# A change to a kernel

A Trainium2 kernel in raw Bass. Each change is traced through the code before it is run; then its result is given, and at the end why.

## The inputs

From the reference program:

~~~python
D_MODEL = 1024
BATCH = 1
SEQ = 256
DEPTH = 2
HEAD_DIM = 64
A_HEADS = D_MODEL // 256
A_VDIM = 2 * HEAD_DIM
A_QK_WIDTH = A_HEADS * 2 * HEAD_DIM
A_V_WIDTH = A_HEADS * A_VDIM
B_HEADS = D_MODEL // 128
B_WIDTH = B_HEADS * HEAD_DIM
IN_WIDTH = 2 * A_QK_WIDTH + A_V_WIDTH + 3 * B_WIDTH
MIX_WIDTH = A_V_WIDTH + B_WIDTH
D_FF = 2816
GRID_W = 64
NA_ROWS = 8
NA_COLS = 16
POOL_WINDOWS = (2, 4, 8, 16)
POOL_GROUPS = 4
POOL_GROUP_DIM = D_MODEL // POOL_GROUPS
ROPE_THETA = 10000.0
Q_BLOCK = 128
EPS = 1e-6
N_MOD = 9
N_EVEN = (DEPTH + 1) // 2
N_ODD = DEPTH // 2
NEG_INF = -1e30
kernel_name = "hybrid_diffattn_natten_pool_macaron_adaln"
_drawn_inputs = setup_inputs
def setup_inputs(seed: int = 0) -> dict:
    key = jax.random.key(seed)
    ks = jax.random.split(key, 17)
    def nrm(k, shape, s):
        return jax.random.normal(k, shape, jnp.float32) * s
    return {
        "x": nrm(ks[0], (BATCH, SEQ, D_MODEL), 1.0),
        "c": nrm(ks[1], (BATCH, D_MODEL), 1.0),
        "ada_w": nrm(ks[2], (DEPTH, D_MODEL, N_MOD * D_MODEL), 0.02),
        "ada_b": nrm(ks[3], (DEPTH, N_MOD * D_MODEL), 0.02),
        "norm_g": 1.0 + nrm(ks[4], (DEPTH, 3, D_MODEL), 0.02),
        "ff_w13": nrm(ks[5], (DEPTH, 2, D_MODEL, 2 * D_FF), D_MODEL ** -0.5),
        "ff_w2": nrm(ks[6], (DEPTH, 2, D_FF, D_MODEL), D_FF ** -0.5),
        "w_in": nrm(ks[7], (N_EVEN, D_MODEL, IN_WIDTH), D_MODEL ** -0.5),
        "w_out": nrm(ks[8], (N_EVEN, MIX_WIDTH, D_MODEL), MIX_WIDTH ** -0.5),
        "a_qk_norm": 1.0 + nrm(ks[9], (N_EVEN, 2, HEAD_DIM), 0.02),
        "a_lambda": nrm(ks[10], (N_EVEN, 4, HEAD_DIM), 0.1),
        "a_subln": 1.0 + nrm(ks[11], (N_EVEN, A_VDIM), 0.02),
        "b_qk_norm": 1.0 + nrm(ks[12], (N_EVEN, 2, HEAD_DIM), 0.02),
        "b_rpb": nrm(ks[13], (N_EVEN, B_HEADS, 2 * NA_ROWS - 1, 2 * NA_COLS - 1), 0.1),
        "pool_w": nrm(ks[14], (N_ODD, POOL_GROUPS, POOL_GROUP_DIM, POOL_GROUP_DIM), POOL_GROUP_DIM ** -0.5),
        "pool_b": nrm(ks[15], (N_ODD, D_MODEL), 0.02),
        "pool_scale": 1.0 + nrm(ks[16], (N_ODD, D_MODEL), 0.1),
    }
def setup_inputs(seed=0):
    import zlib
    import numpy as np
    out = dict(_drawn_inputs(seed))
    spreads = {}
    factors = {'norm_g': 5.25,
     'a_qk_norm': 8.0,
     'a_lambda': 4.857,
     'a_subln': 35.273,
     'b_qk_norm': 8.0,
     'b_rpb': 25.105,
     'pool_b': 54.131,
     'pool_scale': 3.188}
    for name, (base, spread) in spreads.items():
        noise = np.random.default_rng([zlib.crc32(name.encode()), seed]).standard_normal(out[name].shape)
        drawn = base * np.exp(spread * noise) if base else spread * noise
        out[name] = __import__('jax').numpy.asarray(drawn.astype(out[name].dtype))
    for name, factor in factors.items():
        out[name] = (out[name] * factor).astype(out[name].dtype)
    return out
~~~

## The kernel

This version passes the check below. Parts that the changes do not touch are left out, as marked.

~~~python
import math
from contextlib import ExitStack
import numpy as np
import concourse.bass as bass
from concourse import mybir
P = 128
D = 1024
SEQ = 256
TT = SEQ // P
KT = D // P
DFF = 2816
NC = DFF // P
NMOD = 9
HD = 64
A_HEADS = 4
B_HEADS = 8
GRID_W = 64
ROWS = SEQ // GRID_W
# ... lines 19 to 28 left out
AX = mybir.AxisListType
FFN_PAIR = [0, 19, 30, 42]
WIN_PAIR, WOUT_PAIR, POOL_PAIR = 11, 17, 41
# ... lines 32 to 34 left out
PAIRS = NC // 2
GATES = [NMOD * (s // 3) + 3 * (s % 3) + 2 for s in range(6)]
MOD_BANK = 6
FFN_MODS = [2, 8, 13]
H32 = [0, 8, 16, 24, 32, 40]
HLO = [0, 8, 24, 32, 40, 48]
RS_AT = [0, 2, 9, 11, 13, 15]
# ... lines 42 to 48 stand in the diff
    return 4 + 2 * ((PAIRS * f + p) % 2)
# ... lines 50 to 56 stand in the diff
    return tp_head(head) + 1
def mirrored(src):
# ... lines 59 to 64 stand in the diff
                  a_lambda, a_subln, b_qk_normT, b_rpb, pool_w, pool_b, pool_scale,
                  rope_cs, pool_avg, identity, exchange, out):
    ctx = ExitStack()
    with ctx:
        def sb(name, shape, dt=F32):
            return ctx.enter_context(nc.sbuf_tensor(name, shape, dt))
        def sem(name):
            return ctx.enter_context(nc.semaphore(name))
# ... lines 73 to 79 left out
        acc = sb("acc", [P, D])
        x = sb("x", [P, TT, D])
        xn = sb("xn", [P, TT, D])
        hT_hi = sb("hT_hi", [P, KT, SEQ], F32R)
        hT_lo = sb("hT_lo", [P, KT, SEQ], F32R)
        gate = sb("gate", [P, D])
        s_buf = sb("s_buf", [P, 2, SEQ])
        u_buf = sb("u_buf", [P, 2, SEQ])
        u_hi = sb("u_hi", [P, 2, SEQ], F32R)
        u_lo = sb("u_lo", [P, 2, SEQ], F32R)
        arena = sb("arena", [P, 12288])
        bias = arena[:, 0:4096].rearrange("p (t h r c) -> p t h r c", t=TT, h=B_HEADS, r=ROWS)
        qkT = arena[:, 4096:6144].rearrange("p (b n) -> p b n", b=8)
        h32 = qkT
        v_sb = arena[:, 6144:8192].rearrange("p (t n) -> p t n", t=TT)
        mix = arena[:, 8192:10240].rearrange("p (t n) -> p t n", t=TT)
        pooled = arena[:, 0:2048].rearrange("p (j n) -> p j n", j=KT)
        avg = arena[:, 2048:4096].rearrange("p (w t n) -> p w t n", w=4, t=TT)
        pool_gate = mix[:, 0, :]
        e_buf = arena[:, 10240:12288].rearrange("p (s t n) -> p s t n", s=4, t=TT)
# ... lines 100 to 105 left out
        ident = sb("ident", [P, P])
# ... lines 107 to 117 left out
        nmx = sb("nmx", [P, 16, TT])
# ... lines 119 to 121 left out
        ps = ctx.enter_context(nc.psum_tensor("ps", [P, 8, 512], F32))
        first_ada = [raw13[:, 2 + m, :].rearrange("p (a n) -> p a n", a=2) for m in range(2)]
        first_ada += [arena[:, c:c + 2 * D].rearrange("p (a n) -> p a n", a=2) for c in (0, 2 * D, 6 * D, 8 * D)]
        def acc_of(g):
            return xn[:, 0, :] if g in (1, 3, 5, 9, 11, 14, 16) else acc[:, :]
        diag_buf = arena[:, 4096:5120]
        ptT = [s_buf, u_buf]
        raw13_in = [sem(f"raw13_in{i}") for i in range(4)]
        raw2_in = [sem(f"raw2_in{i}") for i in range(2)]
        first_in = [sem(f"first_in{i}") for i in range(6)]
        ada_in = [sem(f"ada_in{i}") for i in range(ADA_RING)]
        hi13_done, lo13_done, unit_used = sem("hi13_done"), sem("lo13_done"), sem("unit_used")
        hi2_done, lo2_done, w2_used = sem("hi2_done"), sem("lo2_done"), sem("w2_used")
        y0_done, y1_half = sem("y0_done"), sem("y1_half")
        x_half = sem("x_half")
        silu_done, u_done = sem("silu_done"), sem("u_done")
        uhi_done, ulo_done = sem("uhi_done"), sem("ulo_done")
        ada_used, mod_ps, mod_red, mod_done = sem("ada_used"), sem("mod_ps"), sem("mod_red"), sem("mod_done")
        diag_done, gate_ps, gate_ready = sem("diag_done"), sem("gate_ps"), sem("gate_ready")
        x_tmp, x_done = sem("x_tmp"), sem("x_done")
        ss_done, rstd_tmp, rstd_done, xn_done = sem("ss_done"), sem("rstd_tmp"), sem("rstd_done"), sem("xn_done")
        xT_done, acol_done = sem("xT_done"), sem("acol_done")
        h32_done, hhi_done, hlo_done = sem("h32_done"), sem("hhi_done"), sem("hlo_done")
        ident_in, adab_in = sem("ident_in"), sem("adab_in")
        small_in, x_in_sem, cond_done = sem("small_in"), sem("x_in_sem"), sem("cond_done")
        setup_done, half_set, bias_in, bias_done = sem("setup_done"), sem("half_set"), sem("bias_in"), sem("bias_done")
        lam_done, setup_step = sem("lam_done"), sem("setup_step")
# ... lines 149 to 155 stand in the diff
        osq_done, ored_done, omul_done, mix_done = sem("osq_done"), sem("ored_done"), sem("omul_done"), sem("mix_done")
        pool_in, avg_in, pool_step = sem("pool_in"), sem("avg_in"), sem("pool_step")
        pool_ps, pooled_done, diff_done = sem("pool_ps"), sem("pooled_done"), sem("diff_done")
        out_sem = sem("out_sem")
        def raw13_count(n):
            return 32 * (n // 4 + 1)
        w13_v = [ff_w13[f // 2, f % 2].rearrange("(k p) n -> p k n", p=P) for f in range(4)]
# ... lines 163 to 174 left out
        def _(sp):
            def load_piece(n, srcs):
                if n >= 4:
                    sp.wait_ge(lo13_done, n - 3)
                for m in range(2):
                    rows, cols = srcs[m].shape[1:]
                    c0 = m * rows * cols
                    sp.dma_start(raw13[:, n % 4, c0:c0 + rows * cols].rearrange("p (k c) -> p k c", c=cols), srcs[m]
# ... lines 183 to 193 left out
            def load_wout(v):
                for half in range(2):
                    load_piece(2 * (WOUT_PAIR + v) + half,
# ... lines 197 to 213 left out
            sp.dma_start(ident[:, :], identity).then_inc(ident_in, 16)
# ... lines 215 to 230 left out
            for f in range(4):
# ... lines 232 to 244 left out
                if f == 0:
                    load_win(1)
                    for t in range(TT):
                        for half in range(2):
                            rq = 2 * t + half
                            for rk in range(ROWS):
                                off = (rk - rq + NA_ROWS - 1) * (2 * NA_COLS - 1) + NA_COLS - GRID_W
                                src = bass.AP(tensor=b_rpb.tensor, offset=off,
                                              ap=[[1, GRID_W], [(2 * NA_ROWS - 1) * (2 * NA_COLS - 1), B_HEADS],
                                                  [1, GRID_W]])
                                sp.dma_start(bias[half * 64:half * 64 + 64, t, :, rk, :], src).then_inc(bias_in, 16)
# ... lines 256 to 270 left out
        def _(pool):
# ... lines 272 to 313 left out
            for t in range(TT):
                for half in range(2):
                    rows = slice(half * 64, half * 64 + 64)
                    low = bias[rows, t, :, :, 0:48].rearrange("p h r c -> p (h r) c")
                    high = bias[rows, t, :, :, 16:64].rearrange("p h r c -> p (h r) c")
                    nc.gpsimd.affine_select(out=low, in_=low, compare_op=ALU.is_ge, fill=NEG,
                                            base=NA_COLS // 2 - (GRID_W - 1),
                                            pattern=[[0, 32], [1, 48]], channel_multiplier=1).then_inc(bias_done, 1)
                    step[0] += 1
                    pool.wait_ge(bias_done, step[0])
                    nc.gpsimd.affine_select(out=high, in_=high, compare_op=ALU.is_ge, fill=NEG,
                                            base=NA_COLS // 2 - 1 - NA_COLS + (GRID_W - 1),
                                            pattern=[[0, 32], [-1, 48]], channel_multiplier=-1).then_inc(bias_done, 1)
                    step[0] += 1
                    pool.wait_ge(bias_done, step[0])
# ... lines 329 to 337 left out
            for n, src in enumerate((pool_b, pool_scale)):
                if n == 0:
                    pool.wait_ge(x_done, 2 * TT)
                pool.dma_start(v_sb[:, n, :], row_bcast(src, D)).then_inc(pool_in, 16)
# ... lines 342 to 345 left out
        def _(act):
            def split_hi(n):
                act.wait_ge(raw13_in[n % 4], raw13_count(n))
                if n >= 2:
                    act.wait_ge(unit_used, n - 1)
                src, (hi, _) = unit_src(n)
                nc.scalar.activation(hi, src, ACT.Copy).then_inc(hi13_done, 1)
            def norm_squares(s, halves=0):
                for t in range(TT):
                    if t == 1 and halves:
                        for m in range(2):
# ... lines 357 to 361 left out
                            ins = nc.scalar.activation(xn[:, 1, c], x[:, 1, c], ACT.Square, scale=D ** -0.5,
                                                       accum_out=ss[:, 1 + m:2 + m])
                        ins.then_inc(ss_done, 1)
# ... lines 365 to 399 left out
            def ffn(f):
                Q0, n0 = NC * f, 2 * FFN_PAIR[f]
# ... lines 402 to 436 left out
            split_hi(1)
# ... lines 438 to 440 left out
            def win_evac(w):
                seg = WIN_SEGS[w]
                for t in range(TT):
# ... lines 444 to 453 left out
                    if seg == "qb" and t == 0:
                        act.wait_ge(tp_fill, 4)
                    nc.scalar.activation(dst, ps[:, 4 + t, :], ACT.Copy).then_inc(win_out, 1)
            tp = [0]
            def tp_evac(dst, scale=1.0, mirror=False):
                tp[0] += 1
                act.wait_ge(tp_fill, tp[0])
                src = ps[:, (tp[0] - 1) % 2, :]
                if mirror:
                    src, dst = mirrored(src), dst.rearrange("p (g n) -> p g n", n=GRID_W)
                nc.scalar.activation(dst, src, ACT.Copy, scale=scale).then_inc(tp_out, 1)
            def qk_evac(ab, part):
                if ab == 1 and part == 0:
                    act.wait_ge(bnorm_done, 1)
                    act.wait_ge(score_done, 2 * A_HEADS)
                for b in (2 * part, 2 * part + 1):
                    tp_evac(qkT[:, 2 * b:2 * b + 2, :].rearrange("p b n -> p (b n)"),
                            1.0 if ab == 0 else bnorm[:, part:part + 1], mirror=ab == 1 and part == 0)
            def squares(n):
                act.wait_ge(win_out, (2, 4, 10, 12)[n])
                if n:
                    act.wait_ge(qred_done, n)
                c0 = (n % 2) * 512
                nc.scalar.activation(gate[:, :].rearrange("p (t n) -> p t n", t=TT), xn[:, :, c0:c0 + 512], ACT.Square
# ... lines 478 to 487 stand in the diff
                if k >= 2:
                    act.wait_ge(pv_done, k - 1)
                tp_evac(ptT[k % 2][:, :, :].rearrange("p a n -> p (a n)"))
            n0 = 2 * WIN_PAIR
            for w in range(12):
                h = w - 9
                if w in (8, 9):
# ... lines 495 to 497 left out
                if h >= 1:
                    weights_evac(h - 1)
                if w >= 1:
                    split_hi(n0 + w + 1)
# ... lines 502 to 509 left out
                    squares(2)
                if h >= 0:
                    exps(2 * h)
                    exps(2 * h + 1)
            win_evac(5)
            squares(3)
            weights_evac(2)
            exps(6)
# ... lines 518 to 523 stand in the diff
                nc.scalar.activation(mix[:, t, 0:512], ps[:, 2 + t, :], ACT.Square).then_inc(osq_done, 1)
            def b_output(m):
# ... lines 526 to 542 stand in the diff
            for n in (36, 37, 38):
                split_hi(n)
            norm_squares(2)
            split_hi(39)
            norm_out(2)
            ffn(1)
            norm_squares(3, halves=2)
            norm_out(3)
# ... lines 551 to 554 left out
            for j in range(KT):
                act.wait_ge(pool_ps, j // 2 + 1)
                nc.scalar.activation(pooled[:, j, :], ps[:, POOL_BANK[j // 2], (j % 2) * 256:(j % 2) * 256 + 256],
                                     ACT.Identity, bias=modc[:, g4, j:j + 1], scale=acol[:, 4, j:j + 1]
                                     ).then_inc(pooled_done, 1)
            split_hi(2 * FFN_PAIR[3])
            norm_squares(5)
            split_hi(2 * FFN_PAIR[3] + 1)
# ... lines 563 to 565 left out
        def _(dve):
            V = nc.vector
            def split_lo(n, part=None):
                dve.wait_ge(hi13_done, n + 1)
                src, (hi, lo) = unit_src(n)
                if part is not None:
                    half = src.shape[1] // 2
                    src, hi, lo = (v[:, part * half:(part + 1) * half] for v in (src, hi, lo))
                ins = V.tensor_tensor(lo, src, hi.bitcast(F32), ALU.subtract)
                if part != 0:
                    ins.then_inc(lo13_done, 1)
# ... lines 577 to 591 left out
            def ada_tile(g, j):
# ... lines 593 to 602 left out
                if j == 0:
# ... lines 604 to 609 left out
                    V.tensor_scalar(dst, w, cond[:, 0:1], None, ALU.mult).then_inc(ada_used, 1)
# ... lines 611 to 614 left out
            def mod_out(g, bank=MOD_BANK):
                dve.wait_ge(mod_ps, g + 1)
                V.tensor_reduce(mraw[:, 0, :], ps[:, bank:bank + 2, :].rearrange("p b (k n) -> p (b k) n", n=P),
                                AX.X, ALU.add).then_inc(mod_red, 1)
# ... lines 619 to 621 left out
            def diag(g, k, scale, dst=diag_buf):
                dve.wait_ge(mod_done, g + 1)
                if k >= 1:
                    dve.wait_ge(gate_ps, k)
                for j in range(KT):
                    V.tensor_scalar(dst[:, j * P:(j + 1) * P], ident[:, :], modc[:, g, j:j + 1], scale,
                                    ALU.mult, ALU.mult).then_inc(diag_done, 1)
# ... lines 629 to 654 left out
            def norm_scale(s, tiles=range(TT)):
                for t in tiles:
                    dve.wait_ge(rstd_done, RS_AT[s] + t + 1)
                    V.tensor_scalar(xn[:, t, :], x[:, t, :], rstd[:, t:t + 1], None, ALU.mult).then_inc(xn_done, 1)
            def split_h(j, src=h32, n=2):
                h, hi, lo = (v[:, j:j + n, :].rearrange("p j n -> p (j n)") for v in (src, hT_hi, hT_lo))
                V.tensor_copy(hi, h).then_inc(hhi_done, 1)
                hhi_n[0] += 1
                dve.wait_ge(hhi_done, hhi_n[0])
                V.tensor_tensor(lo, h, hi.bitcast(F32), ALU.subtract).then_inc(hlo_done, n)
# ... lines 665 to 677 left out
            def ffn(f):
                Q0, n0 = NC * f, 2 * FFN_PAIR[f]
                for p in range(PAIRS):
                    last = p == PAIRS - 1
                    tiles = f < 3 and not last
# ... lines 683 to 711 left out
            def mixer_setup():
                V.tensor_scalar(bnorm[:, 0:1], bnorm[:, 0:1], SCALE, None, ALU.mult).then_inc(bnorm_done, 1)
                V.tensor_scalar(gnorm[:, 0, :], gnorm[:, 0, :], SCALE, None, ALU.mult).then_inc(setup_step, 1)
# ... lines 715 to 721 left out
                V.tensor_scalar(subln[:, :], subln[:, :], 1.0 - LAM0, None, ALU.mult).then_inc(setup_step, 1)
                V.tensor_tensor(lamb[:, 0:4:2, :], lamb[:, 0:4:2, :], lamb[:, 1:4:2, :], ALU.mult).then_inc(setup_step, 1)
                dve.wait_ge(setup_step, 7)
                V.tensor_reduce(lam[:, 0:2], lamb[:, 0:4:2, :], AX.X, ALU.add).then_inc(lam_done, 1)
# ... lines 726 to 734 left out
            split_lo(0)
# ... lines 736 to 739 left out
            split_lo(1)
# ... lines 741 to 744 left out
            def qk_sums(n):
                dve.wait_ge(sq_done, n + 1)
                V.tensor_reduce(ss[:, 16 * (n % 2):16 * (n % 2) + 16], gate[:, :].rearrange("p (g d) -> p g d", d=HD),
                                AX.X, ALU.add).then_inc(qred_done, 1)
            def qk_scale(n):
                dve.wait_ge(rstd_done, RS_AT[1] + 2 + n + 1)
                rs = rstd[:, 16 * (n % 2):16 * (n % 2) + 16].rearrange("p (t h) -> p t h", t=TT)
                for t in range(TT):
                    qk = xn[:, t, (n % 2) * 512:(n % 2) * 512 + 512].rearrange("p (h d) -> p h d", d=HD)
                    V.tensor_tensor(qk, qk, rs[:, t, :].unsqueeze(2).to_broadcast([P, 8, HD]), ALU.mult
                                    ).then_inc(qk_done if n >= 2 else qk_step, 1)
            def qk_tables(n, cs):
                dve.wait_ge(qk_step, 6 * n + 2)
                for t in range(TT):
                    qk = xn[:, t, n * 512:n * 512 + 512].rearrange("p (h d) -> p h d", d=HD)
                    V.tensor_tensor(mix[:, cs, t * 512:t * 512 + 512].rearrange("p (h d) -> p h d", d=HD), qk,
                                    rope_g[:, cs, t, n, :].unsqueeze(1).to_broadcast([P, 8, HD]), ALU.mult
                                    ).then_inc(qk_step, 1)
            def qk_rotate(n):
                dve.wait_ge(qk_step, 6 * n + 6)
                qk = xn[:, :, n * 512:n * 512 + 512].rearrange("p t (h d) -> p t h d", d=HD)
                xc, xs = (mix[:, cs, :].rearrange("p (t h d) -> p t h d", t=TT, d=HD) for cs in range(2))
                V.tensor_tensor(qk[:, :, :, 0:32], xc[:, :, :, 0:32], xs[:, :, :, 32:64], ALU.subtract
                                ).then_inc(qk_done, 1)
                V.tensor_tensor(qk[:, :, :, 32:64], xs[:, :, :, 0:32], xc[:, :, :, 32:64], ALU.add
# ... lines 770 to 787 stand in the diff
                dve.wait_ge(erec_done, 2 * h + 1)
                V.tensor_scalar(erec[:, 2 * h + 1, :], erec[:, 2 * h + 1, :], lam[:, 0:1], None, ALU.mult
                                ).then_inc(erec_done, 1)
                dve.wait_ge(erec_done, 2 * h + 2)
                a, b = (2 * h) % 4, (2 * h + 1) % 4
                for t in range(TT):
                    V.tensor_scalar(e_buf[:, b, t, :], e_buf[:, b, t, :], erec[:, 2 * h + 1, t:t + 1], None, ALU.mult
                                    ).then_inc(comb_tmp, 1)
                for t in range(TT):
                    dve.wait_ge(comb_tmp, 2 * h + t + 1)
                    V.scalar_tensor_tensor(e_buf[:, a, t, :], e_buf[:, a, t, :], erec[:, 2 * h, t:t + 1],
                                           e_buf[:, b, t, :], ALU.mult, ALU.add).then_inc(comb_done, 1)
            n0 = 2 * WIN_PAIR
            for w in range(12):
                h = w - 9
                if h >= 0:
                    row_max(2 * h)
                    row_max(2 * h + 1)
# ... lines 806 to 808 left out
                if w >= 1:
                    split_lo(n0 + w + 1)
# ... lines 811 to 813 left out
                if w == 3:
# ... lines 815 to 818 left out
                    V.tensor_scalar(lam[:, 0:1], lam[:, 0:1], -LAM0, None, ALU.add).then_inc(lam_done, 1)
# ... lines 820 to 824 left out
                    mod_out(7)
                    qk_tables(0, 0)
                if w == 6:
                    qk_tables(0, 1)
                    qk_rotate(0)
                if w == 7:
                    qk_scale(1)
# ... lines 832 to 837 stand in the diff
                    qk_scale(2)
            row_max(6)
            row_max(7)
# ... lines 841 to 847 stand in the diff
                                ALU.add).then_inc(ored_done, 1)
            def a_scale(t):
                dve.wait_ge(rstd_done, RS_AT[1] + 2 + 4 + 1)
                m = mix[:, t, 0:512].rearrange("p (h d) -> p h d", d=P)
                V.tensor_tensor(m, ps[:, 2 + t, :].rearrange("p (h d) -> p h d", d=P),
                                rstd[:, 4 * t:4 * t + 4].unsqueeze(2).to_broadcast([P, 4, P]), ALU.mult
                                ).then_inc(omul_done, 1)
                dve.wait_ge(omul_done, t + 1)
                V.tensor_tensor(m, m, subln[:, :].unsqueeze(1).to_broadcast([P, 4, P]), ALU.mult
                                ).then_inc(mix_done, 1)
            def normalise(b):
                u = 2 * A_HEADS + b
                dve.wait_ge(exp_done, 2 * (u + 1))
                V.reciprocal(erec[:, u, :], esum[:, u, :]).then_inc(erec_done, 1)
                dve.wait_ge(erec_done, 2 * A_HEADS + b + 1)
                for t in range(TT):
                    V.tensor_scalar(e_buf[:, u % 4, t, :], e_buf[:, u % 4, t, :], erec[:, u, t:t + 1], None, ALU.mult
                                    ).then_inc(en_done, 1)
            def b_output(m):
                dve.wait_ge(mixb_hi, m + 1)
                hi, lo = (v[:, 4 + 2 * m:6 + 2 * m, :].rearrange("p j (g n) -> p (j g) n", n=GRID_W)
                          for v in (hT_hi, hT_lo))
# ... lines 870 to 887 stand in the diff
                split_lo(n)
            make_acol(2)
            residual(2, unit_used, 2 * WOUT_PAIR + 4)
            norm(2, 2 * FFN_PAIR[1])
            split_lo(2 * FFN_PAIR[1] + 1)
            ffn(1)
            make_acol(3)
# ... lines 895 to 900 left out
            split_lo(2 * POOL_PAIR + 1)
            dve.wait_ge(pool_in, 32)
            dve.wait_ge(gate_ready, 5)
            V.tensor_tensor(gate[:, :], pool_gate, v_sb[:, 1, :], ALU.mult).then_inc(pool_step, 1)
            for j2 in range(KT // 2):
# ... lines 906 to 910 left out
                split_h(2 * j2, pooled)
# ... lines 912 to 915 left out
            split_lo(2 * FFN_PAIR[3] + 1)
# ... lines 917 to 919 left out
        def _(pe):
            mm = nc.tensor.matmul
            def norm(s):
                for t in range(TT):
                    pe.wait_ge(xn_done, 2 * s + t + 1)
                    for j in range(KT):
                        c0 = (j % 2) * 256 + t * P
                        ins = nc.tensor.transpose(ps[:, norm_bank(s, j), c0:c0 + P], xn[:, t, j * P:(j + 1) * P],
                                                  ident[:, :])
                        if t == TT - 1 and j % 2:
                            ins.then_inc(xT_done, 1)
            def three(out, pairs, first, last, shared=False):
                for m, (a, b) in enumerate(pairs):
                    ins = mm(out, a, b, start=first and m == 0, stop=last and m == len(pairs) - 1,
                             skip_group_check=shared)
                return ins
            def w13(f, p, half):
                n = 2 * (FFN_PAIR[f] + p) + half
                pe.wait_ge(lo13_done, n + 1)
                for kk in range(4):
                    k = 4 * half + kk
                    if p == 0:
                        pe.wait_ge(hlo_done, HLO[SUB_OF_FFN[f]] + k + 1)
                    hh, hl = hT_hi[:, k, :], hT_lo[:, k, :]
                    for ab in range(2):
                        for q in range(2):
# ... lines 946 to 948 left out
                            ins = three(dst, ((wh, hh), (wh, hl), (wl, hh)), k == 0 and q == 0, k == KT - 1, shared=True)
                ins.then_inc(unit_used, 1)
            def w2_last(Q):
                p = Q % 2
                uh, ul = u_hi[:, p, P:2 * P], u_lo[:, p, P:2 * P]
                for h in range(2):
                    wh, wl = hi2[:, p, h * 512:h * 512 + 512], lo2[:, p, h * 512:h * 512 + 512]
                    for m, (a, b) in enumerate(((uh, wh), (uh, wl), (ul, wh))):
                        ins = mm(ps[:, 2 + h, :], a, b, start=False, stop=m == 2)
                    ins.then_inc(w2_used if h else y1_half, 1)
            def w2(Q, tiles=range(TT), last=False, done=w2_used):
                first = Q % NC == 0
# ... lines 961 to 963 left out
                for t in tiles:
# ... lines 965 to 969 left out
                    for h in range(2):
                        wh = hi2[:, p, h * 512:h * 512 + 512]
                        ins = mm(ps[:, 2 * t + h, :], ul, wh, start=False, stop=last)
                if done is not None:
                    ins.then_inc(done, 1)
            def mod_sum(g, bank=MOD_BANK):
                pe.wait_ge(ada_used, KT * (g + 1))
                for j in range(KT):
                    c0 = (j % 4) * P
                    ins = nc.tensor.transpose(ps[:, bank + j // 4, c0:c0 + P], acc_of(g)[:, j * P:(j + 1) * P],
                                              ident[:, :])
                ins.then_inc(mod_ps, 1)
            def gate_row(k, bank=MOD_BANK, src=diag_buf):
                pe.wait_ge(diag_done, KT * (k + 1))
                for h in range(2):
                    ins = mm(ps[:, bank + h, :], ones[:, :], src[:, h * 512:h * 512 + 512], start=True, stop=True)
                ins.then_inc(gate_ps, 1)
# ... lines 987 to 1027 left out
            def proj(n, out_of, tiles=range(TT), hs=None, by_k=False, start=False, stop=False, done=True, t0_done=None):
                pe.wait_ge(lo13_done, n + 1)
                order = [(t, kk) for kk in range(4) for t in tiles] if by_k else [(t, kk) for t in tiles for kk in range(4)]
                for t, kk in order:
                    k = 4 * (n % 2) + kk
                    if hs is not None:
                        pe.wait_ge(hlo_done, hs + k + 1)
                    if start and kk == 0 and n % 2 == 0 and n >= 2 * WIN_PAIR + 2 and n < 2 * WOUT_PAIR:
                        pe.wait_ge(win_out, n - 2 * WIN_PAIR - 2 + t + 1)
                    tok = slice(t * P, (t + 1) * P)
                    hh, hl = hT_hi[:, k, tok], hT_lo[:, k, tok]
                    wh, wl = (v[:, n % 2, kk * 512:kk * 512 + 512] for v in (hi13, lo13))
                    ins = three(out_of(t), ((hh, wh), (hh, wl), (hl, wh)), start and kk == 0, stop and kk == 3)
                    if t0_done is not None and kk == 3:
                        ins.then_inc(t0_done, 1)
                        t0_done = None
                if done:
                    ins.then_inc(unit_used, 1)
            def wout_ps(v):
                return lambda t: ps[:, MIX_Y_BANK[t] + v, :]
            tp = [0]
            def tp_bank():
                n = tp[0]
                if n >= 2:
                    pe.wait_ge(tp_out, n - 1)
                tp[0] += 1
                return n % 2
            def qk_transpose(ab, part):
                pe.wait_ge(qk_done, 4 * ab + 2 * part + 2)
                for b2 in (2 * part, 2 * part + 1):
                    bank = tp_bank()
                    for b in range(2):
                        for t in range(TT):
                            blk = 2 * b2 + b
                            ins = nc.tensor.transpose(ps[:, bank, b * 256 + t * P:b * 256 + t * P + P],
                                                      xn[:, t, blk * P:(blk + 1) * P], ident[:, :])
# ... lines 1064 to 1078 stand in the diff
                if k < A_HEADS:
                    pe.wait_ge(comb_done, 2 * (k + 1))
                    slot = (2 * k) % 4
                else:
                    u = 2 * A_HEADS + k - A_HEADS
                    pe.wait_ge(en_done, 2 * (k - A_HEADS + 1))
                    slot = u % 4
                for kt in range(2):
                    for t in range(TT):
                        ins = nc.tensor.transpose(ps[:, bank, kt * 256 + t * P:kt * 256 + t * P + P],
                                                  e_buf[:, slot, t, kt * P:(kt + 1) * P], ident[:, :])
                ins.then_inc(tp_fill, 1)
            def values(k):
                pe.wait_ge(tp_out, tp_head(k) + 1)
                if k == 0:
                    pe.wait_ge(win_out, 6)
                if k == A_HEADS:
                    pe.wait_ge(win_out, 8)
                    pe.wait_ge(omul_done, 2)
                if k < A_HEADS:
                    for t in range(TT):
                        for kt in range(2):
                            ins = mm(ps[:, 2 + t, k * P:(k + 1) * P], ptT[k % 2][:, kt, t * P:(t + 1) * P],
                                     v_sb[:, kt, k * P:(k + 1) * P], start=kt == 0, stop=kt == 1)
                else:
                    b = k - A_HEADS
                    rows = slice((b % 2) * HD, (b % 2) * HD + HD)
                    dst = ps[rows, 2 + b // 4, (b // 2 % 2) * 256:(b // 2 % 2) * 256 + 256]
                    for kt in range(2):
                        ins = mm(dst, v_sb[:, kt, 512 + b * HD:512 + (b + 1) * HD], ptT[k % 2][:, kt, :],
                                 start=kt == 0, stop=kt == 1)
                ins.then_inc(pv_done, 1)
            n0 = 2 * WIN_PAIR
            for w in range(12):
# ... lines 1113 to 1115 left out
                if h >= 0:
                    scores(2 * h, 4)
                    scores(2 * h + 1, 4)
                proj(n0 + w, lambda t: ps[:, 4 + t, :], hs=HLO[1] if w < 2 else None, by_k=w < 2,
# ... lines 1120 to 1124 left out
                if h >= 0:
                    weights_transpose(h)
                if h >= 1:
                    values(h - 1)
            scores(6, 4)
            scores(7, 4)
            values(2)
            qk_transpose(1, 0)
# ... lines 1133 to 1161 stand in the diff
            norm(2)
            ffn(1)
            norm(3)
            pe.wait_ge(mod_red, 13)
            ffn(2)
            norm(4)
            pe.wait_ge(avg_in, 16)
            for j in range(KT):
                for kt in range(TT):
                    t0 = kt * (P - max(WINDOWS) // 2)
                    c0 = (j % 2) * 256
                    ins = mm(ps[:, POOL_BANK[j // 2], c0 + t0:c0 + SEQ], xn[:, kt, j * P:(j + 1) * P],
                             avg[:, j // 2, kt, t0:], start=kt == 0, stop=kt == 1)
                if j % 2:
                    ins.then_inc(pool_ps, 1)
            for g in range(4):
# ... lines 1178 to 1182 left out
                for t in range(TT):
                    mm(ps[:, 2 * t + g // 2, (g % 2) * 256:(g % 2) * 256 + 256], ident[:, :],
                       v_sb[:, 0, g * 256:(g + 1) * 256], start=True, stop=False)
                pe.wait_ge(hlo_done, HLO[4] + 2 * g + 2)
                for t in range(TT):
                    for kk in range(2):
                        k = 2 * g + kk
                        tok = slice(t * P, (t + 1) * P)
# ... lines 1191 to 1193 left out
                        dst = ps[:, 2 * t + g // 2, (g % 2) * 256:(g % 2) * 256 + 256]
                        ins = three(dst, ((hh, wh), (hh, wl), (hl, wh)), False, kk == 1)
                    if g == 3 and t == 0:
                        ins.then_inc(y0_done, 1)
                if g % 2:
                    ins.then_inc(unit_used, 1)
# ... lines 1200 to 1235 left out
~~~

## The check

Each version is built for the chip and then run in the instruction-level simulator with its race detector on. The run must end, and the outputs must be finite and agree with the reference within bounds. A version can fail by a data race, a semaphore race, a deadlock, NaN or inf, wrong values, a read of memory that it has not written, or a refusal by the build. The simulator fills memory that was never written with NaN and refuses most reads of bytes that still belong to an earlier tile.

## Change 1, to the kernel above

~~~diff
--- before.py
+++ after.py
@@ -42,7 +42,7 @@
 POOL_BANK = [2, 3, 6, 7]
 WIN_COLS = [0, 1, 2, 5, 3, 4]
 WIN_SEGS = ("qa", "ka", "va", "vb", "qb", "kb")
-TP_MIX = (16, 18)
+TP_MIX = (18, 19)
 def norm_bank(s, j):
     return ([0, 1, 2, 3], [6, 7, 0, 1], [0, 1, 4, 5], [6, 7, 0, 1], [5, 0, 1, 4], [4, 5, 0, 1])[s][j // 2]
 def pair_bank(f, p):
@@ -50,7 +50,7 @@
 def spare_bank(f, p):
     return 4 + 2 * ((PAIRS * f + p + 1) % 2)
 def tp_head(k):
-    return 4 + k + sum(k >= first for first in (3, 3, 4, 4, 8, 9))
+    return 4 + k + sum(k >= first for first in (3, 3, 4, 4, 10, 10))
 def slot_free(u):
     before = u - 4
     head = before // 2 if before < 2 * A_HEADS else before - 2 * A_HEADS + A_HEADS
@@ -59,6 +59,10 @@
     rows, (step, n) = src.ap[0], src.ap[1]
     return bass.AP(tensor=src.tensor, offset=src.offset + step * (GRID_W - 1),
                    ap=[rows, [step * GRID_W, n // GRID_W], [-step, GRID_W]])
+def score_bank(u):
+    if u < 2 * A_HEADS:
+        return 6 + u % 2
+    return 6 - 2 * (u // 2 % 2) + u % 2
 def row_bcast(src, n):
     return bass.AP(tensor=src.tensor, offset=src.offset, ap=[[0, P], [1, n]])
 def build_program(nc, x_in, c_col, ada_w, ada_bT, norm_gT, ff_w13, ff_w2, w_in, w_out, a_qk_norm,
@@ -149,7 +153,7 @@
         win_out, seg_ps = sem("win_out"), sem("seg_ps")
         sq_done, qred_done, qk_step, qk_done = sem("sq_done"), sem("qred_done"), sem("qk_step"), sem("qk_done")
         tp_fill, tp_out = sem("tp_fill"), sem("tp_out")
-        score_done, nmx_tmp, nmx_done, exp_done = sem("score_done"), sem("nmx_tmp"), sem("nmx_done"), sem("exp_done")
+        score_done, nmx_done, exp_done = sem("score_done"), sem("nmx_done"), sem("exp_done")
         biased = sem("biased")
         bnorm_done, en_done, mixb_hi = sem("bnorm_done"), sem("en_done"), sem("mixb_hi")
         erec_done, comb_tmp, comb_done, pv_done = sem("erec_done"), sem("comb_tmp"), sem("comb_done"), sem("pv_done")
@@ -478,10 +482,10 @@
                                      ).then_inc(sq_done, 1)
             def exps(u):
                 act.wait_ge(nmx_done, u + 1)
-                if 4 <= u < 2 * A_HEADS:
+                if u >= 4 and u < 2 * A_HEADS:
                     act.wait_ge(tp_fill, slot_free(u))
                 for t in range(TT):
-                    src = ps[:, 6 + u % 2, t * 256:t * 256 + 256] if u < 2 * A_HEADS else e_buf[:, u % 4, t, :]
+                    src = ps[:, score_bank(u), t * 256:t * 256 + 256] if u < 2 * A_HEADS else e_buf[:, u % 4, t, :]
                     nc.scalar.activation(e_buf[:, u % 4, t, :], src, ACT.Exp,
                                          bias=nmx[:, u, t:t + 1], accum_out=esum[:, u, t:t + 1]).then_inc(exp_done, 1)
             def weights_evac(k):
@@ -518,6 +522,7 @@
             exps(7)
             qk_evac(1, 0)
             weights_evac(3)
+            split_hi(n0 + 13)
             qk_evac(1, 1)
             act.wait_ge(pv_done, A_HEADS)
             for t in range(TT):
@@ -526,17 +531,20 @@
                 act.wait_ge(pv_done, A_HEADS + 4 * m + 4)
                 nc.scalar.activation(hT_hi[:, 4 + 2 * m:6 + 2 * m, :].rearrange("p j (g n) -> p (j g) n", n=GRID_W),
                                      mirrored(ps[:, 2 + m, :]), ACT.Copy).then_inc(mixb_hi, 1)
-            for b in range(B_HEADS + 2):
-                if b < B_HEADS:
-                    exps(8 + b)
-                if b >= 2:
-                    weights_evac(2 + b)
-                if b == 3:
-                    split_hi(n0 + 13)
-                if b in (5, 6):
-                    tp_evac(gate[:, (b - 5) * 512:(b - 5) * 512 + 512])
-                if b == 8:
-                    b_output(0)
+            for b in range(4):
+                exps(8 + b)
+            for b in (4, 6):
+                weights_evac(b)
+                weights_evac(b + 1)
+                exps(8 + b)
+                exps(9 + b)
+            weights_evac(8)
+            weights_evac(9)
+            for m in range(2):
+                tp_evac(gate[:, m * 512:m * 512 + 512])
+            b_output(0)
+            weights_evac(10)
+            weights_evac(11)
             b_output(1)
             act.wait_ge(hlo_done, HLO[1] + 8 + 4)
             gate_copy(1)
@@ -770,18 +778,17 @@
                                 ).then_inc(qk_done, 1)
             def row_max(u):
                 dve.wait_ge(score_done, u + 1)
-                scores = ps[:, 6 + u % 2, :].rearrange("p (t n) -> p t n", t=TT)
-                if u >= 2 * A_HEADS:
-                    dve.wait_ge(bias_done, 8)
-                    dve.wait_ge(tp_fill, slot_free(u))
-                    V.tensor_tensor(e_buf[:, u % 4, :, :], scores,
-                                    bias[:, :, u - 2 * A_HEADS, :, :].rearrange("p t r c -> p t (r c)"), ALU.add
-                                    ).then_inc(biased, 1)
-                    scores = e_buf[:, u % 4, :, :]
-                    dve.wait_ge(biased, u - 2 * A_HEADS + 1)
-                V.tensor_reduce(nmx[:, u, :], scores, AX.X, ALU.max).then_inc(nmx_tmp, 1)
-                dve.wait_ge(nmx_tmp, u + 1)
-                V.tensor_scalar(nmx[:, u, :], nmx[:, u, :], -1.0, None, ALU.mult).then_inc(nmx_done, 1)
+                V.tensor_reduce(nmx[:, u, :], ps[:, score_bank(u), :].rearrange("p (t n) -> p t n", t=TT), AX.X, ALU.max,
+                                negate=True).then_inc(nmx_done, 1)
+            def biased_max(u):
+                v = u - 2 * A_HEADS
+                dve.wait_ge(score_done, 2 * A_HEADS + v // 2 + 1)
+                dve.wait_ge(bias_done, 8)
+                dve.wait_ge(tp_fill, slot_free(u))
+                V.tensor_tensor(e_buf[:, u % 4, :, :], ps[:, score_bank(u), :].rearrange("p (t n) -> p t n", t=TT),
+                                bias[:, :, v, :, :].rearrange("p t r c -> p t (r c)"), ALU.add).then_inc(biased, 1)
+                dve.wait_ge(biased, v + 1)
+                V.tensor_reduce(nmx[:, u, :], e_buf[:, u % 4, :, :], AX.X, ALU.max, negate=True).then_inc(nmx_done, 1)
             def combine(h):
                 dve.wait_ge(exp_done, 2 * (2 * h + 2))
                 V.reciprocal(erec[:, 2 * h:2 * h + 2, :], esum[:, 2 * h:2 * h + 2, :]).then_inc(erec_done, 1)
@@ -832,6 +839,8 @@
                     qk_tables(1, 0)
                 if h >= 0:
                     combine(h)
+                if w == 9:
+                    diag(GATES[1], 1, 1.0, acc[:, :])
                 if w == 10:
                     qk_sums(2)
                 if w == 11:
@@ -841,7 +850,7 @@
             qk_sums(3)
             combine(3)
             qk_scale(3)
-            diag(GATES[1], 1, 1.0, acc[:, :])
+            split_lo(n0 + 13)
             def a_output(t):
                 dve.wait_ge(osq_done, t + 1)
                 V.tensor_reduce(ss[:, 4 * t:4 * t + 4], mix[:, t, 0:512].rearrange("p (h d) -> p h d", d=P), AX.X,
@@ -870,18 +879,22 @@
                 V.tensor_tensor(lo, mirrored(ps[:, 2 + m, :]), hi.bitcast(F32), ALU.subtract).then_inc(hlo_done, 2)
             a_output(0)
             a_output(1)
-            for b in range(B_HEADS + 1):
-                if b < B_HEADS:
-                    row_max(8 + b)
-                if b >= 1:
-                    normalise(b - 1)
-                if b in (1, 2):
-                    a_scale(b - 1)
-                if b == 4:
-                    split_lo(n0 + 13)
-                if b in (7, 8):
-                    dve.wait_ge(tp_out, TP_MIX[b - 7] + 1)
-                    split_h(2 * (b - 7), gate[:, :].rearrange("p (j n) -> p j n", n=SEQ))
+            for b in range(4):
+                biased_max(8 + b)
+            normalise(0)
+            normalise(1)
+            a_scale(0)
+            a_scale(1)
+            for b in (4, 6):
+                biased_max(8 + b)
+                biased_max(9 + b)
+                normalise(b - 2)
+                normalise(b - 1)
+            normalise(6)
+            normalise(7)
+            for m in range(2):
+                dve.wait_ge(tp_out, TP_MIX[m] + 1)
+                split_h(2 * m, gate[:, :].rearrange("p (j n) -> p j n", n=SEQ))
             b_output(0)
             b_output(1)
             for n in (36, 37):
@@ -1064,15 +1077,27 @@
                     ins.then_inc(tp_fill, 1)
             def scores(u, tp_need):
                 pe.wait_ge(tp_out, tp_need)
-                if 2 <= u < 2 * A_HEADS + 2:
+                if u >= 2:
                     pe.wait_ge(exp_done, 2 * (u - 1))
-                elif u >= 2 * A_HEADS + 2:
-                    pe.wait_ge(biased, u - 2 * A_HEADS - 1)
-                v = u % (2 * A_HEADS)
+                v = u
                 rows = slice((v % 2) * 64, (v % 2) * 64 + 64)
                 for t in range(TT):
-                    ins = mm(ps[:, 6 + u % 2, t * 256:t * 256 + 256], qkT[rows, v // 2, t * P:(t + 1) * P],
+                    ins = mm(ps[:, score_bank(u), t * 256:t * 256 + 256], qkT[rows, v // 2, t * P:(t + 1) * P],
                              qkT[rows, 4 + v // 2, :], start=True, stop=True)
+                ins.then_inc(score_done, 1)
+            def score_pair(m):
+                pe.wait_ge(tp_out, 12)
+                if m == 0:
+                    pe.wait_ge(exp_done, 4 * A_HEADS)
+                elif m == 1:
+                    pe.wait_ge(win_out, 12)
+                else:
+                    pe.wait_ge(biased, 2 * (m - 1))
+                for t in range(TT):
+                    for v in range(2):
+                        rows = slice(v * 64, v * 64 + 64)
+                        ins = mm(ps[:, score_bank(8 + 2 * m + v), t * 256:t * 256 + 256],
+                                 qkT[rows, m, t * P:(t + 1) * P], qkT[rows, 4 + m, :], start=True, stop=True)
                 ins.then_inc(score_done, 1)
             def weights_transpose(k):
                 bank = tp_bank()
@@ -1133,29 +1158,33 @@
             weights_transpose(3)
             values(3)
             qk_transpose(1, 1)
-            for b in range(B_HEADS + 3):
-                if b < B_HEADS:
-                    scores(8 + b, 12)
-                if 2 <= b < B_HEADS + 2:
-                    weights_transpose(2 + b)
-                if b in (5, 6):
+            score_pair(0)
+            score_pair(1)
+            for m in range(4):
+                weights_transpose(4 + 2 * m)
+                weights_transpose(5 + 2 * m)
+                if m < 2:
+                    score_pair(m + 2)
+                if m >= 1:
+                    values(2 + 2 * m)
+                    values(3 + 2 * m)
+                if m == 2:
                     pe.wait_ge(mix_done, 2)
-                    bank = tp_bank()
-                    for jj in range(2):
-                        for t in range(TT):
-                            j = 2 * (b - 5) + jj
-                            ins = nc.tensor.transpose(ps[:, bank, jj * 256 + t * P:jj * 256 + t * P + P],
-                                                      mix[:, t, j * P:(j + 1) * P], ident[:, :])
-                    ins.then_inc(tp_fill, 1)
-                if b == 9:
-                    pe.wait_ge(exp_done, 2 * (2 * A_HEADS + B_HEADS))
-                    gate_row(1, src=acc[:, :])
-                    proj(2 * WOUT_PAIR, wout_ps(0), tiles=[0], hs=HLO[1] + 8, start=True, done=False)
-                if b == 10:
-                    pe.wait_ge(hlo_done, HLO[1] + 8 + 6)
-                    proj(2 * WOUT_PAIR, wout_ps(0), tiles=[1], start=True)
-                if b >= 3:
-                    values(1 + b)
+                    for b in range(2):
+                        bank = tp_bank()
+                        for jj in range(2):
+                            for t in range(TT):
+                                j = 2 * b + jj
+                                ins = nc.tensor.transpose(ps[:, bank, jj * 256 + t * P:jj * 256 + t * P + P],
+                                                          mix[:, t, j * P:(j + 1) * P], ident[:, :])
+                        ins.then_inc(tp_fill, 1)
+            pe.wait_ge(biased, B_HEADS)
+            gate_row(1, src=acc[:, :])
+            proj(2 * WOUT_PAIR, wout_ps(0), tiles=[0], hs=HLO[1] + 8, start=True, done=False)
+            values(10)
+            values(11)
+            pe.wait_ge(hlo_done, HLO[1] + 8 + 6)
+            proj(2 * WOUT_PAIR, wout_ps(0), tiles=[1], start=True)
             proj(2 * WOUT_PAIR + 1, wout_ps(0), hs=HLO[1] + 8, stop=True)
             proj(2 * WOUT_PAIR + 2, wout_ps(1), start=True)
             proj(2 * WOUT_PAIR + 3, wout_ps(1), stop=True, t0_done=y0_done)
~~~

### Trace

1. Hunks in order.
- `TP_MIX` becomes (18, 19), and `tp_head`'s thresholds become (3,3,4,4,10,10).
- New `score_bank`; `nmx_tmp` is dropped.
- `exps` reads PSUM through `score_bank`.
- ACT: `split_hi(n0 + 13)` moves up, and the B-head loop is regrouped by pairs.
- DVE: `row_max` uses `negate=True`, and `biased_max` is new. `diag(GATES[1], 1, 1.0, acc)` moves to `w == 9`, `split_lo(n0 + 13)` moves up, and the B loop is regrouped.
- PE: `scores` now serves only u<8. `score_pair` is new, using banks 6,7 and 4,5. The B loop is regrouped, and `gate_row(1)` waits on `biased` instead of `exp_done`.

2. Do transpose indices agree on all engines? PE fills: qk (0,0) and (0,1) take 0-3, heads 0-2 take 4-6, qk (1,0) takes 7,8, head 3 takes 9, qk (1,1) takes 10,11. Then heads 4,5 take 12,13, heads 6,7 take 14,15, heads 8,9 take 16,17, the mix pair takes 18,19, and heads 10,11 take 20,21. `tp_head(3)`=4+3+2=9, `tp_head(4)`=12, `tp_head(9)`=17, `tp_head(10)`=4+10+6=20. `TP_MIX` (18,19) fits. ACT evacuates 4,5 | 6,7 | 8,9 | mix | 10,11, the same order. The numbering closes.

3. Score banks. u=8,9 give 6,7; u=10,11 give 6-2=4 and 5; 12,13 give 6,7; 14,15 give 4,5. `score_done` reaches 8 after `scores(7)`, then goes up one per pair. `biased_max(8)` and (9) wait for 9, (10) and (11) for 10, (15) for 12. Each wait names its own pair.

4. Who frees each bank?
- Pair 0 waits `exp_done` 16: exps 0..7 at two each, the last readers of 6,7.
- Pair 1 waits `win_out` 12: six `win_evac` calls at two each, the last readers of 4,5.
- Pair 2 waits `biased` 2: the adds of u=8,9 have read 6,7.
- Pair 3 waits `biased` 4, covering u=10,11 on 4,5.
For u≥8 the later reduce and the exps read `e_buf`, not PSUM, so `biased` suffices.

5. Do the two row tiles inside a pair collide? `rows` 0-63 write bank 6 or 4, rows 64-127 write bank 7 or 5. The Trainium skill's PSUM page makes a collision of different row tiles a matter of one bank; here banks differ. One increment sits on the last matmul; the TensorE page states that matmuls start and end in program order, so it covers all four.

6. `e_buf` slots through `slot_free(u)`. u=8,9: head 2, wait 7. u=10,11: head 3, wait 10. u=12: head 4, wait 13; u=15: head 7, wait 16. Each is the transpose that last read that slot. `biased_max` makes this wait before writing, then waits `biased` v+1 before reducing. `nmx_done` rises once per u, so `exps(u)` waiting u+1 is exact. `negate=True` turns max into minus max with one instruction, so the removed multiply and its wait are both unnecessary. The printed lines cannot confirm that keyword on the builder; its meaning matches the need.

7. Deadlock over the first trip. PE issues pairs 0 and 1. DVE does `biased_max` 8..11; ACT exps 8..11; DVE `normalise(0)`, (1) set `en_done` 4. PE transposes heads 4,5 (tp 12,13 need `tp_out` 11,12, from `qk_evac(1, 1)`), then pair 2. `a_scale` waits on `rstd_done`; its producer is left out, but its inputs come from `a_output`, issued earlier. Nothing returns to PE.

8. Middle trip. DVE `biased_max(12)`, (13) need `score_done` 11, then `normalise(2)`, (3) need `exp_done` 22 and 24, done. PE head 6 needs `en_done` 6 and `tp_out` 13; ACT's `weights_evac(4)` needs `pv_done` 3. Head 7 needs `tp_out` 14. Pair 3 then goes out; `values(4)` needs `omul_done` 2, already reached by DVE; (4) and (5) give `pv_done` 6. ACT's `weights_evac(6)`, (7) need `pv_done` 5 and 6. No cycle, and `ptT[k % 2]` is free each time.

9. Last trips. m=2: heads 8,9 need `tp_out` 15,16, and `values(6)`, (7) follow. Mix tp 18 needs `tp_out` 17 (head 8, needing `pv_done` 7); tp 19 needs 18. m=3: heads 10,11 need `tp_out` 19,20, which are the `gate` evacuations; ACT does these before `b_output(0)`. `b_output(0)` needs `pv_done` 8, present. `weights_evac(10)`, (11) need `pv_done` 9,10 from `values(8)`, (9), issued after both transposes. Then `values(10)` needs `tp_out` 21 and (11) 22. `b_output(1)` needs `pv_done` 12. The queues drain.

10. `gate_row(1)` lost its `exp_done` 32 wait. It writes banks 6,7, whose last readers are the adds of u=12,13; `biased` 8 covers them. It also covers u=14,15 on banks 4,5. Where does tile 0 of the projection go? `MIX_Y_BANK` is left out. Tile 1's wait for `HLO[1] + 8 + 6` points to bank 2, freed by `b_output(0)`. Tile 0 could hardly be 0 or 1, being issued between head 11's transpose and `values(10)` both before and now; if it is 4, `biased` 8 orders it. Banks 2/3 while `b_output(0)` reads bank 2: `values(8..11)` write 2 + 4//4 = 3, so they are apart.

11. `diag` into `acc` at `w == 9`. Is `acc` still accumulating modulation 7? `mod_out(7)` stands before `if w == 6` and waits `mod_ps` 8, so PE has finished reading `acc`. `FFN_MODS[1]` is 8, so the next accumulation belongs to `ffn(1)`, after `residual(2)`. `modc` row `GATES[1]`=5 is ready by then, and `gate_ps` 1 is old. Some lines of the loop are left out; nothing printed writes `acc` between.

12. `split_hi(35)` early. n=22+13=35 needs `unit_used` 34, the projection at w=11 that last read half 1 of `hi13`/`lo13`. The load of piece 35 needs `lo13_done` 32, reached by the `split_lo` at w=8. DVE's `split_lo(35)` waits `hi13_done` 36. ACT's work ahead of it, `qk_evac(1, 0)` and `weights_evac(3)`, needs only `qk_scale(2)` and `combine(3)`, both earlier on DVE. Piece order remains 34, 35, 36.

13. `gate` reuse. `qk_sums(3)` read it before `mix_done`, so the mix evacuation follows. `split_h` waits `tp_out` 19 and 20, then `gate_copy(1)` waits `hlo_done` 8+8+4=20, exactly two splits. The projection of unit 35 needs 24, reached with both `b_output` calls. Closed.

14. Forecast: no fault found. The riskiest new access is `score_pair(1)` and (3) using banks 4,5 next to window evacuation and the output projection; `pe.wait_ge(win_out, 12)` and `pe.wait_ge(biased, B_HEADS)` close it. The remaining risk is the unprinted `MIX_Y_BANK` and the `negate` keyword.

Verdict before the run: it passes the check (chance of passing: 88 in 100).

### Result

The version passed the check.

## Why change 1 passed

A near version deadlocked:

~~~text
DeadlockException: Deadlock detected!
simulate(): machine quiescent with 42 timeline(s) still parked — deadlock:
  core 0 I-1383: parked on SemWait { wait: SyncWait { sync_type: semaphore, id: 176, ant_name: Some("pv_done"), wait_mode: sem_ge_imm, wait_value: Some(7), wait_reg: None }, receive_overhead_ns: 4 }
  core 0 I-238: parked on SemWait { wait: SyncWait { sync_type: semaphore, id: 117, ant_name: Some("lo13_done"), wait_mode: sem_ge_imm, wait_value: Some(37), wait_reg: None }, receive_overhead_ns: 0 }
[cut]
~~~

From that version to this one:

~~~diff
--- before.py
+++ after.py
@@ -1166,4 +1166,7 @@
                 if m < 2:
                     score_pair(m + 2)
+                if m >= 1:
+                    values(2 + 2 * m)
+                    values(3 + 2 * m)
                 if m == 2:
                     pe.wait_ge(mix_done, 2)
@@ -1176,7 +1179,4 @@
                                                           mix[:, t, j * P:(j + 1) * P], ident[:, :])
                         ins.then_inc(tp_fill, 1)
-                if m >= 1:
-                    values(2 + 2 * m)
-                    values(3 + 2 * m)
             pe.wait_ge(biased, B_HEADS)
             gate_row(1, src=acc[:, :])
~~~

The place where it could most easily have broken is the m=2 trip of the PE loop, where two fills from `mix` share the transpose banks with the heads.

The rule is in the code. Fill n waits `pe.wait_ge(tp_out, n - 1)`, and `weights_evac(k)` waits `act.wait_ge(pv_done, k - 1)`. Heads 8 and 9 are fills 16 and 17, so the first `mix` fill, 18, needs `tp_out` 17. That is the evacuation of head 8, which needs `pv_done` 7, the count that `values(6)` brings. This version issues `values(6)` and `values(7)` before the `mix` block, so the count arrives.

The near version had those two calls after the `mix` block. PE stopped at fill 18, ACT stopped in `weights_evac(8)`, and `values(6)` stood behind the stopped PE instruction. The message shows the ACT side exactly: a wait on `pv_done` with value 7. The PE wait on `tp_out` 17 is not in the printed part. The parked `lo13_done` 37 is likely downstream: it is the value `load_piece` uses for piece 40.

The lines that differ are only the position of the two `values` calls.

On a chip. No chip run of this version is shown, and a pass in the simulator leaves that open.

The trace in hindsight. The forecast was right. Step 9 decided it: "Mix tp 18 needs `tp_out` 17 (head 8, needing `pv_done` 7)", with `values(6)` and `values(7)` placed first.

Step 6 is false in "the transpose that last read that slot" for u=9 and u=11. Heads 2 and 3 transpose slots 0 and 2; slots 1 and 3 were last read by `combine`, which the transpose's `comb_done` wait covers.

Step 12 is false in "needs only `qk_scale(2)` and `combine(3)`": those calls also wait `score_done` 8, `bnorm_done` 1 and `pv_done` 2.

Steps 7, 10 and 11 rested partly on left-out lines; tile 0's bank in step 10 was a guess. The pass settles, in the simulator, `negate` and the doubt about `MIX_Y_BANK`.

To carry over. When transposes and the matmuls that free their evacuation buffers are regrouped on one in-order engine, check for each fill that the count needed by the earlier evacuation it waits for comes from an instruction issued before that fill's own wait.
